# A change to a kernel

A Trainium2 kernel in Tile. Each change is traced through the code before it is run; then its result is given, and at the end why.

## The inputs

From the reference program:

~~~python
D_MODEL = 1024
BATCH = 1
SEQ = 512
DEPTH = 1
GRID_W = 64
CTX_LEN = 256
EPS = 1e-6
N_MOD = 6
SSD_EXPAND = 2
D_SSD = SSD_EXPAND * D_MODEL
SSD_HEADDIM = 64
SSD_HEADS = D_SSD // SSD_HEADDIM
SSD_GROUPS = 4
SSD_HPG = SSD_HEADS // SSD_GROUPS
SSD_STATE = 128
SSD_CONV = 3
SSD_CHUNK = 128
D_BC = SSD_GROUPS * SSD_STATE
D_XBC = D_SSD + 2 * D_BC
DT_MIN = 1e-3
DT_MAX = 1e-1
ATT_HEADS = 16
ATT_KV_HEADS = 4
ATT_GROUP = ATT_HEADS // ATT_KV_HEADS
ATT_HEADDIM = 64
WINDOW = 128
ATT_BLOCK = 128
D_Q = ATT_HEADS * ATT_HEADDIM
D_KV = ATT_KV_HEADS * ATT_HEADDIM
ROPE_BASE = 10000.0
D_FF = 2816
FFN_CONV = 3
N_BRANCH = 2
Z0 = 0
XBC0 = Z0 + D_SSD
DT0 = XBC0 + D_XBC
Q0 = DT0 + 2 * SSD_HEADS
K0 = Q0 + D_Q
V0 = K0 + D_KV
G0 = V0 + D_KV
D_IN = G0 + N_BRANCH * D_MODEL
kernel_name = 'hybrid_ssd_swa_convffn_dit_block'
_drawn_inputs = setup_inputs
def setup_inputs(seed: int = 0) -> dict:
    key = jax.random.key(seed)
    ks = jax.random.split(key, 24)
    f32 = jnp.float32
    def nrm(k, shape, scale):
        return jax.random.normal(k, shape, f32) * scale
    dt0 = jnp.exp(jax.random.uniform(ks[10], (DEPTH, 2, SSD_HEADS), f32,
                                     math.log(DT_MIN), math.log(DT_MAX)))
    return {
        'x': nrm(ks[0], (BATCH, SEQ, D_MODEL), 1.0),
        'c': nrm(ks[1], (BATCH, D_MODEL), 1.0),
        'ctx': nrm(ks[2], (BATCH, CTX_LEN, D_MODEL), 1.0),
        'c_ctx': nrm(ks[3], (D_MODEL,), 1.0),
        'w_mod': nrm(ks[4], (DEPTH, D_MODEL, N_MOD * D_MODEL), 0.5 * D_MODEL ** -0.5),
        'b_mod': nrm(ks[5], (DEPTH, N_MOD * D_MODEL), 0.01),
        'norm1_g': 1.0 + nrm(ks[6], (DEPTH, D_MODEL), 0.05),
        'norm2_g': 1.0 + nrm(ks[7], (DEPTH, D_MODEL), 0.05),
        'w_in': nrm(ks[8], (DEPTH, D_MODEL, D_IN), D_MODEL ** -0.5),
        'ssd_conv_w': nrm(ks[9], (DEPTH, SSD_CONV, D_XBC), SSD_CONV ** -0.5),
        'ssd_conv_b': nrm(ks[11], (DEPTH, D_XBC), 0.01),
        'ssd_dt_bias': dt0 + jnp.log(-jnp.expm1(-dt0)),
        'ssd_a_log': jnp.log(jax.random.uniform(ks[12], (DEPTH, 2, SSD_HEADS), f32, 1.0, 16.0)),
        'ssd_d': 1.0 + nrm(ks[13], (DEPTH, SSD_HEADS), 0.1),
        'ssd_norm_g': 1.0 + nrm(ks[14], (DEPTH, D_SSD), 0.05),
        'w_o_ssd': nrm(ks[15], (DEPTH, D_SSD, D_MODEL), D_SSD ** -0.5),
        'w_o_att': nrm(ks[16], (DEPTH, D_Q, D_MODEL), D_Q ** -0.5),
        'att_sink': nrm(ks[17], (DEPTH, ATT_HEADS), 0.5),
        'w_out': nrm(ks[18], (DEPTH, D_MODEL, D_MODEL), D_MODEL ** -0.5),
        'w_up': nrm(ks[19], (DEPTH, D_MODEL, 2 * D_FF), D_MODEL ** -0.5),
        'ffn_conv_w': nrm(ks[20], (DEPTH, FFN_CONV, 2 * D_FF), FFN_CONV ** -0.5),
        'ffn_conv_b': nrm(ks[21], (DEPTH, 2 * D_FF), 0.01),
        'w_down': nrm(ks[22], (DEPTH, D_FF, D_MODEL), D_FF ** -0.5),
        'final_g': 1.0 + nrm(ks[23], (D_MODEL,), 0.05),
    }
def setup_inputs(seed=0):
    import zlib
    import numpy as np
    out = dict(_drawn_inputs(seed))
    spreads = {}
    factors = {'ctx': 3.87,
     'b_mod': 5.243,
     'norm1_g': 4.355,
     'norm2_g': 3.575,
     'ssd_conv_b': 23.441,
     'ssd_d': 55.552,
     'ssd_norm_g': 6.632,
     'att_sink': 8.0,
     'ffn_conv_b': 8.0}
    for name, (base, spread) in spreads.items():
        noise = np.random.default_rng([zlib.crc32(name.encode()), seed]).standard_normal(out[name].shape)
        drawn = base * np.exp(spread * noise) if base else spread * noise
        out[name] = __import__('jax').numpy.asarray(drawn.astype(out[name].dtype))
    for name, factor in factors.items():
        out[name] = (out[name] * factor).astype(out[name].dtype)
    return out
~~~

## The kernel

This version passes the check below. Parts that the changes do not touch are left out, as marked.

~~~python
from contextlib import ExitStack
import numpy as np
import concourse.bass as bass
import concourse.tile as tile
from concourse import bacc, bass_utils, mybir
from concourse._compat import with_exitstack
F32 = mybir.dt.float32
F32R = mybir.dt.float32r
U8 = mybir.dt.uint8
AF = mybir.ActivationFunctionType
ALU = mybir.AluOpType
AX = mybir.AxisListType
PSUM = bass.MemoryType.PSUM
DRAM = bass.MemoryType.DRAM
P = 128
D = 1024
L = 512
# ... lines 18 to 65 left out
):
    nc = tc.nc
    V, S, G, T = nc.vector, nc.scalar, nc.gpsimd, nc.tensor
    cpool = ctx.enter_context(tc.tile_pool(name="cpool", bufs=1))
# ... lines 70 to 72 left out
    dpool = ctx.enter_context(tc.tile_pool(name="dpool", bufs=1, space=DRAM))
# ... lines 74 to 86 left out
    def dump(name, ap):
        if dbg is not None and name in dbg:
            nc.sync.dma_start(dbg[name], ap)
    def accb():
        return bank("acc")
    def misb():
        return bank("mis")
# ... lines 94 to 97 left out
    for i, n in enumerate((3, 3, 2)):
# ... lines 99 to 148 left out
    def weave(a, b):
        r, n, m = [], len(a), len(b)
        for i in range(n):
            r.append(a[i])
            r += b[i * m // n : (i + 1) * m // n]
        return r
    BETWEEN = []
    def gemm(targets, w, nk=KT, m=P, k0=0, first=True, last=True, ks=None):
        hi, lo = w
        for k in range(nk) if ks is None else ks:
# ... lines 159 to 165 left out
            if BETWEEN and k % 3 == 1:
                BETWEEN.pop(0)()
    ident = cpool.tile([P, P], F32, name="ident")
# ... lines 169 to 185 left out
    zs_d = dpool.tile([16, P, L], F32, name="zs_d")
# ... lines 187 to 195 left out
    def rms_sums(ps, part, nblk, c, first, last, late=False):
        for i in range(nblk):
# ... lines 198 to 201 left out
            if i == 0 and late:
                tc.keep_in_program_order(m)
    def rms_root(ps, nblk, eps):
# ... lines 205 to 207 left out
        G.tensor_tensor(rs[:, :nblk], ms[:, :nblk], phalf[:, :nblk], ALU.pow)
        return rs
    def rms_spread(rs, nblk, late=False, new=None):
        pb = (new or misb)()
        for i in range(nblk):
            m = T.transpose(pb[:, i * P : (i + 1) * P], rs[:, i : i + 1].to_broadcast([P, P]), ident)
            if i == 0 and late:
                tc.keep_in_program_order(m)
# ... lines 216 to 218 left out
    def rms_sums_of(parts, nblk, c, eps, new=None, late=False):
        ps = (new or misb)()
        for n, part in enumerate(parts):
            rms_sums(ps, part, nblk, c, n == 0, n == len(parts) - 1, late)
        return rms_root(ps, nblk, eps)
    def rms_scale(parts, nblk, c, eps, new=None):
        return rms_spread(rms_sums_of(parts, nblk, c, eps, new), nblk, new=new)
# ... lines 226 to 229 left out
    class Plan:
# ... lines 231 to 234 left out
        def add(self, name, engine, cost, needs, rank, emit, whole=True, load=0.11, late=False):
            self.atoms[name] = dict(
                name=name, engine=engine, cost=cost, needs=needs, rank=rank, emit=emit, whole=whole, load=load,
                late=late, start=None,
            )
        def order(self, free, done=(), bus=0.0):
            atoms, NEXT = self.atoms, self.NEXT
            todo = {e: sorted((a for a in atoms.values() if a["engine"] == e), key=lambda a: a["rank"]) for e in NEXT}
            left = {e: sum(not a["late"] for a in q) for e, q in todo.items()}
            free, last, order = {**dict.fromkeys(NEXT, 0.0), **free}, dict.fromkeys(NEXT, (0.0, True)), []
            for n in done:
# ... lines 246 to 249 left out
                order.append(a)
# ... lines 251 to 267 left out
            while any(todo.values()):
                best = None
                for e, q in todo.items():
                    one = None
                    for a in q[:1] if e == "SP" else q:
                        if a["late"] and left[e]:
# ... lines 274 to 293 left out
                left[e] -= not a["late"]
                order.append(a)
# ... lines 296 to 311 left out
    with tc.tile_pool(name="spool", bufs=1) as sp:
# ... lines 313 to 320 left out
        G.memset(csil32, 0.0)
        G.memset(s32, 0.0)
        G.memset(phalf, -0.5)
        G.memset(rmsc[:, 0:1], 1.0 / D)
        G.memset(rmsc[:, 1:2], 0.5 / D)
        V.memset(ones, 1.0)
        S.activation(csil, ccs, AF.Tanh, scale=0.5)
# ... lines 328 to 332 left out
        pg = [misb() for _ in range(NG)]
        def tables():
            V.tensor_reduce(sel2, ident.rearrange("p (g i) -> p i g", g=4)[:, 0:2, :], axis=AX.X, op=ALU.add)
            V.tensor_copy(sel4, ident.rearrange("p (g i) -> p g i", g=4)[:, :, 0])
# ... lines 337 to 350 left out
        def load_atom(name, kb, emit, needs=()):
            atom(name, "SP", kb / 381.0, list(needs), len(loads), emit)
            loads.append(name)
# ... lines 354 to 371 left out
        def load_vec():
            nc.sync.dma_start(vec, vecs)
            nc.sync.dma_start(ident, ident_d)
# ... lines 375 to 388 left out
        def mod_rows(j, u):
            w = mod_raw.pop(2 * j + u)
            for k in range(4):
                z = slice(32 * k, 32 * k + 32)
# ... lines 393 to 408 left out
        def x_high(j):
            hi_[j] = sp.tile([P, L], F32R, tag="ah", name="ah", bufs=2)
            S.activation(hi_[j], xs_[:, j, :], AF.Copy, scale=a1[:, j, 0:1])
# ... lines 412 to 431 left out
        def product2(n, k, t):
# ... lines 433 to 435 left out
            part(B_[n, "g"], ("G", n), 3 * KT, w, (hlh[:, k, :], hll[:, k, :]), t)
# ... lines 437 to 452 left out
        def root(x, n):
            B_["r" + x] = cpool.tile([P, 4], F32, tag="rs", name="rs", bufs=2)
            G.tensor_tensor(B_["r" + x][:, :n], B_["m" + x][:, :n], phalf[:, :n], ALU.pow)
# ... lines 456 to 467 left out
        def bias_put():
            for v, n in ((0, 3), (1, 2)):
                S.activation(gb[:, v : v + 2 * n - 1 : 2], pbias[:, 256 + 3 * v : 256 + 3 * v + n], AF.Copy, scale=0.5)
        def gate(i):
            t = tmp("tb")
            S.activation(t, pg[i], AF.Tanh, scale=0.5, bias=gb[:, i : i + 1])
            nc.sync.dma_start(ts_d[i], t)
# ... lines 475 to 534 left out
        for x, q, n, add, R in (("l", ssq, 4, "ad7", 400), ("c", cq, 2, "ac7", 760)):
# ... lines 536 to 540 left out
        for i in range(NG):
# ... lines 542 to 544 left out
            atom("g%d" % i, "ACT", 0.69, needs, 850 + i, lambda i=i: gate(i))
# ... lines 546 to 552 left out
        for n in range(2):
            for j in range(KT):
                x = ("hi", "lo") if j >= NU else ("hh", "hl")
                for t in range(3):
                    needs = [("kh", "kh", "kl")[t] + str(n), x[t == 1] + str(j)]
                    R = 1000 + 100 * (1 - n) + (j - NU) % KT * 3 + t
                    atom("G%d.%d.%d" % (n, j, t), "PE", 0.2275, needs, R, lambda n=n, j=j, t=t: product2(n, j, t))
# ... lines 560 to 563 left out
    dump("h", raw(hlh[:, 0, :]))
    def z_step(i):
        def fn(w):
# ... lines 567 to 569 left out
            S.activation(t, ps, AF.Tanh, scale=0.5)
            o = tmp("te")
            V.scalar_tensor_tensor(o, t, 1.0, ps, ALU.add, ALU.mult)
            nc.sync.dma_start(zs_d[i], o)
        return [("z", i)], fn
    def g_step(i):
        def fn(w):
# ... lines 577 to 579 left out
            S.activation(t, ps, AF.Tanh, scale=0.5)
# ... lines 581 to 583 left out
    def m_step(i):
        cg, kk = i // 4, i % 4
        def fn(r):
# ... lines 587 to 596 left out
            if kk == 3:
                ps = misb()
                for c in range(4):
                    T.transpose(ps[:, c * P : (c + 1) * P], acc[:, c * P : (c + 1) * P], ident)
                z = slice(4 * cg, 4 * cg + 4)
# ... lines 602 to 614 left out
    def rope_swap(ps, sw, i, scale):
        d, s = ((0, 32), (32, 0), (64, 96), (96, 64))[i]
        S.activation(sw[d : d + 32, :], ps[s : s + 32, :], AF.Copy, scale=scale)
    def rope_cos(ps, scale):
        r = tmp("tb")
        V.scalar_tensor_tensor(r, ps, scale, cosb, ALU.mult, ALU.mult)
# ... lines 621 to 624 left out
    def rope(ps, scale):
        sw = tmp("ta")
        for i in range(4):
            rope_swap(ps, sw, i, scale)
        r = rope_cos(ps, scale)
# ... lines 630 to 640 left out
    KL, KC = slice(0, L), slice(L, 768)
    def k_step(t):
        def fn(w, r=None):
# ... lines 644 to 650 left out
            S.activation(rc[:, :LC], pc[:, :LC], AF.Copy, scale=-0.125)
# ... lines 652 to 671 left out
    def v_step(*w):
        pos = [misb() for _ in range(5)] + [accb()]
        for k in range(KT):
            wh, wl = (z[:, (k % 3) * 320 : (k % 3 + 1) * 320] for z in w[k // 3])
            for t, po in enumerate(pos):
                hh, hl, c0 = (hlh, hll, t) if t < 4 else (hch, hcl, t - 4)
                c, o = slice(c0 * P, (c0 + 1) * P), po[:, 0:320]
# ... lines 679 to 682 left out
        for t, po in enumerate(pos):
# ... lines 684 to 701 left out
    def block_atoms(n, turned):
# ... lines 703 to 705 left out
        parts = (con, lat) if b == 3 else (lat, con)
        cols = parts[0] + parts[1]
# ... lines 708 to 712 left out
        def score(i):
# ... lines 714 to 719 left out
            for z in parts:
                for v, k in enumerate((khi, klo)):
# ... lines 722 to 726 left out
        def least(i):
            h = 4 * j + i
            p = d["p"][i] = a2p.tile([P, 640], F32, tag="p", name="p", bufs=NP_)
            V.tensor_tensor_reduce(
                p[:, :w], d["ps"][i][:, o0 : o0 + w], m, op0=ALU.add, op1=ALU.min, scale=1.0,
                scalar=nsink[:, h : h + 1], accum_out=d["mneg"][:, i : i + 1],
            )
        def exps(i):
            p = d["p"][i][:, :w]
            S.activation(p, p, AF.Exp, bias=d["mneg"][:, i : i + 1], scale=-1.0, accum_out=d["den"][:, i : i + 1])
# ... lines 737 to 742 left out
        def norm(i):
            p, e = d["p"][i][:, :w], d["es"][:, i : i + 1]
            if i % 2:
                S.activation(p, p, AF.Copy, scale=e)
            else:
                V.tensor_scalar(p, p, e, None, ALU.mult)
        def turn(x, i):
            if x not in d["pt"]:
                d["pt"][x] = bank("pt")
            T.transpose(d["pt"][x][:, i * P : (i + 1) * P], d["p"][i][:, x * P : (x + 1) * P], ident)
# ... lines 753 to 767 left out
        def out_sum():
# ... lines 769 to 774 left out
            if n == 3:
                dump("att", att[:, 0, :])
        def of(k, back):
            return divmod(k - back, 4) if k >= back else None
        for i in range(4):
# ... lines 780 to 785 left out
            if k >= NP_:
                f, g = of(k, NP_)
                needs.append("T%d.%d.%d" % (f, (3, 4, 4, 3)[f % 4], g))
# ... lines 789 to 796 left out
        for x in range(c):
            g, nx = len(turned), "%d.%d" % (n, x)
            turned.append(nx)
# ... lines 800 to 813 left out
    def product_atoms(g, key, accs):
# ... lines 815 to 827 left out
        def high():
            if g + 1 < len(BESIDE):
                RAW.append(load_raw(BESIDE[g + 1]))
# ... lines 831 to 835 left out
        def rope_part(f):
            scale = -0.125 if kind == "k" else 1.0
            if f == "ctx":
                d["rc"] = tmp("te")
                S.activation(d["rc"][:, :LC], d["pc"][:, :LC], AF.Copy, scale=scale)
            elif f == 0:
                d["sw"] = tmp("ta")
            if f in range(4):
                rope_swap(d["ps"], d["sw"], f, scale)
            elif f == "cos":
                d["rp"] = rope_cos(d["ps"], scale)
# ... lines 847 to 860 left out
        def gate():
            d["t"] = tmp("tb")
            S.activation(d["t"], d["ps"], AF.Tanh, scale=0.5)
        def gate_put():
            o = tmp("te")
            V.scalar_tensor_tensor(o, d["t"], 1.0, d["ps"], ALU.add, ALU.mult)
            nc.sync.dma_start(zs_d[t], o)
        last, late = "G%s.7" % G_, g >= OLD
        was = ["G%d.7" % (g - 2)] if g > 1 else []
        rw = R - 2e6 if g != 1 else -500
        atom("w" + G_, "ACT", 1.05, was, rw, high, late=g > OLD)
        atom("v" + G_, "DVE", 1.225, ["w" + G_], rw, low, late=g > OLD)
        ks = range(-4 if kind == "k" else 0, 8)
        for k in ks:
            needs = ["v" + G_]
            if k > ks[0]:
                needs.append("G%s.%d" % (G_, k - 1))
            elif g:
                needs.append("G%d.%d" % (g - 1, 5 if BESIDE[g - 1][0] == kind == "oa" else 7))
            if k in (0, -4):
                needs += accs[-2] if len(accs) > 1 else []
                accs.append(["tc"] if k else [a + G_ for a in {"z": "u", "oa": "t"}.get(kind, "tx")])
            if kind == "oa":
                needs += ["al%d" % k]
            atom("G%s.%d" % (G_, k), "PE", 0.681 if k >= 0 else 0.722, needs, R + k, lambda k=k: piece(k), late=late)
        was = [{"z": "u", "oa": "t"}.get(BESIDE[g - 2][0], "z") + "%d" % (g - 2)] if g > 1 else []
        if kind == "oa":
            atom("t" + G_, "ACT", 0.6, [last] + was, R - 2e6, put, late=late)
            return
        if kind == "z":
            atom("t" + G_, "ACT", 0.6, [last] + was, R - 2e6, gate, late=late)
            atom("u" + G_, "DVE", 0.69, ["t" + G_], R - 2e6, gate_put, late=late)
# ... lines 893 to 896 left out
        if kind == "k":
            atom("tc", "ACT", 0.38, ["G%s.-1" % G_], R - 2e6, lambda: rope_part("ctx"))
# ... lines 899 to 908 left out
    def turn_atoms():
        d = {}
        def turn(t0, t1):
            d[t0] = bank("pt")
            for t in range(t0, t1):
                T.transpose(d[t0][:64, (t - t0) * P : (t - t0 + 1) * P], F["steps"][:, t * 64 : (t + 1) * 64], ident)
# ... lines 915 to 918 left out
        for i, z in enumerate(((0, 4), (4, 6))):
# ... lines 920 to 922 left out
    def tables():
        d, prev = {}, []
        def op(name, engine, cost, fn, needs=None, rank=2e7):
            atom("D" + name, engine, cost, ["D" + n for n in (prev[-1:] if needs is None else needs)], rank, fn, late=True)
            prev.append(name)
# ... lines 928 to 951 left out
        def recip(i):
            z = slice(128 * i, 128 * i + 128)
            V.reciprocal(d["u2"][:, z], d["u2"][:, z])
        def scan(i, c):
            r, z = slice(64 * i, 64 * i + 64), slice(c * P, (c + 1) * P)
# ... lines 957 to 960 left out
        def ends(a):
            cs3 = d["cs"].rearrange("p (c t) -> p c t", t=P)
            V.tensor_copy(d["tt"][64 * a : 64 * a + 64, :], cs3[64 * a : 64 * a + 64, :, 0 if a else P - 1])
            for x in range(2):
                (r0, r1), n = rows(a, x), 128 if x else 384
                z = slice(32 * a, 32 * a + 32)
# ... lines 967 to 981 left out
        op("3", "ACT", 0.5, act("e", "e", AF.Exp, scale=-1.0))
# ... lines 983 to 1012 left out
    def table_turns(d, turned):
        def turn(n, m):
            d["p" + n] = bank("pt")
            for c in range(3):
                T.transpose(
                    d["p" + n][:, c * m : (c + 1) * m], d[n][P - m :, c * P : (c + 1) * P], ident[P - m :, P - m :]
                )
        def put(n, o):
# ... lines 1021 to 1024 left out
            for i, z in enumerate(o()):
# ... lines 1026 to 1029 left out
        ):
            g = len(turned)
            turned.append("D" + n)
            atom("TD" + n, "PE", 0.33, ["D" + x, "l" + turned[g - 3]], -1.0, lambda n=n, m=m: turn(n, m), load=0.055, late=True)
            atom("lD" + n, "ACT", 0.6, ["TD" + n], -1.0, lambda n=n, o=o: put(n, o), late=True)
# ... lines 1035 to 1052 left out
    OLD = len(BESIDE)
# ... lines 1054 to 1061 left out
    for g, key in enumerate(BESIDE):
# ... lines 1063 to 1065 left out
    RAW.append(load_raw(BESIDE[0]))
    bpool, epool = ExitStack(), ExitStack()
    with tc.manual_schedule(engines={mybir.EngineType.PE, mybir.EngineType.Activation, mybir.EngineType.DVE}):
        for a in order:
            if not a["late"]:
# ... lines 1071 to 1079 left out
        for a in order:
            if a["late"]:
# ... lines 1082 to 1086 left out
    zp = zpool.enter_context(tc.tile_pool(name="zpool", bufs=1, side="right", reuse_waits="tile"))
    bp = bpool.enter_context(tc.tile_pool(name="bpool", bufs=1, reuse_waits="tile"))
    def conv_half(ps, n, base_w, base_b, i, stride, o):
        S.activation(o[:, :n], ps[:, :n], AF.Identity, scale=hcol(base_w, stride + i), bias=hcol(base_b, i))
# ... lines 1091 to 1106 left out
    def turn(n=None):
        for t, n_, put in TURN[:n]:
            ps = misb()
            for c in range(n_):
                T.transpose(ps[:, c * P : (c + 1) * P], t[:, c * P : (c + 1) * P], ident)
            put(ps)
        del TURN[:n]
    def proj_steps(g):
        d = GR[g]
        def b_fn(w):
            d["xs"] = bp.tile([P, 4, 512], F32, tag="xs", name="xs", bufs=2)
            d["xsc"] = bp.tile([P, 2, 512], F32, tag="xsc", name="xsc", bufs=1)
            d["Bkc"] = bp.tile([P, 2, P], F32, tag="Bkc", name="Bkc", bufs=2)
            d["Bk"] = bp.tile([P, 4, P], F32, tag="Bk", name="Bk", bufs=2)
            d["BT"] = bp.tile([P, L], F32, tag="BT", name="BT", bufs=2)
# ... lines 1122 to 1128 left out
            for t, n, k in ((d["BT"], 4, d["Bk"]), (BTc, 2, d["Bkc"])):
                TURN.append((t, n, lambda ps, n=n, k=k: S.copy(flat(k), ps[:, : n * P])))
        def c_fn(w):
            d["CT"] = bp.tile([P, L], F32, tag="CT", name="CT", bufs=2)
            pl = accb()
            gemm([LAT(pl)], w)
            turn()
            conv_silu(pl, L, 20 + g, d["CT"])
        def x_fn(ct, w):
            i = 4 * g + ct
            pl, pc = accb(), accb()
            gemm([LAT(pl)], w)
            turn()
            gemm([CTX(pc)], w)
            for pp, n, dst in ((pl, L, d["xs"]), (pc, LC, d["xsc"])):
                xl = tmp("tc")
                conv_silu(pp, n, i, xl)
                TURN.append(
                    (
                        xl,
                        n // P,
                        lambda ps, n=n, dst=dst: S.copy(
                            dst[:, :, ct * P : (ct + 1) * P], ps[:, :n].rearrange("p (a b) -> p a b", b=P)
                        ),
                    )
                )
        r = [([("x", 16 + g)], b_fn), ([("x", 20 + g)], c_fn)]
        for ct in range(4):
            r.append(([("x", 4 * g + ct)], lambda w, ct=ct: x_fn(ct, w)))
        return r
    SQUARES = []
    def square(last=False):
        yz = SQUARES.pop(0)
        if "ssq" not in F:
            F["ssq"] = True
            tc.keep_in_program_order(S.activation(ssq, yz, AF.Square))
        else:
            sq = tmp("ta") if last else zp.tile([P, 512], F32, tag="th", name="sq", bufs=1)
            tc.keep_in_program_order(S.activation(sq, yz, AF.Square))
            G.tensor_tensor(ssq, ssq, sq, ALU.add)
    def ssd_steps(g):
        d = GR[g]
        def weigh(x, c, w):
            xw = bp.tile([P, 512], F32, tag="xw", name="xw", bufs=2)
            V.tensor_tensor(h8(xw), h8(x[:, c, :]), bc64(w), ALU.mult)
            return xw
        def new_state(dr):
            return bp.tile([P, 512], F32, tag="st%d" % dr, name="st", bufs=4 if dr else 2)
        def weigh_in(dr, c):
            return weigh(d["xs"], c, TD[:, c, dr, 8 * g : 8 * g + 8])
        def advance(s, dr, c, xw):
            z0 = 32 * dr + 8 * g
            ps = misb()
            T.matmul(ps, d["Bk"][:, c, :], xw, start=True, stop=True)
            n = new_state(dr)
            G.tensor_tensor(h8(n), h8(s), bc64(eT[:, z0 : z0 + 8, c]), ALU.mult)
            V.tensor_tensor(n, n, ps, ALU.add)
            return n
        def states():
            d["Sb"] = [None] * 4
            def weigh_ctx(dr):
                d["xw"] = [weigh(d["xsc"], c, TD[:, 4 + c, dr, 8 * g : 8 * g + 8]) for c in range(2)]
            def sum_ctx(dr):
                ps = misb()
                for c in range(2):
                    T.matmul(ps, d["Bkc"][:, c, :], d["xw"][c], start=c == 0, stop=c == 1)
                n = new_state(dr)
                S.copy(n, ps)
                if dr:
                    d["Sb"][3] = n
                else:
                    d["Sf"] = n
            def first():
                weigh_ctx(1)
            BETWEEN.extend([lambda: turn(1), turn])
            def second():
                sum_ctx(1)
                weigh_ctx(0)
            def third():
                sum_ctx(0)
                d["xw"] = weigh_in(1, 3)
            def back(c):
                d["Sb"][c - 1] = advance(d["Sb"][c], 1, c, d["xw"])
# ... lines 1212 to 1218 stand in the diff
            fb = []
            for dr in range(2):
                f = bp.tile([P, 8, P], F32, tag="fb", name="fb", bufs=4)
                a = bass.AP(
                    tensor=cs_d.tensor, offset=cs_d.offset + (32 * dr + 8 * g) * L + c * P, ap=[[0, P], [L, 8], [1, P]]
                )
                nc.sync.dma_start(f, a)
                fb.append(f)
            cb = misb()
# ... lines 1228 to 1236 stand in the diff
            d["E"], d["coef"] = [], coef
            for q in range(2):
                E = bp.tile([P, 4, P], F32, tag="E", name="E", bufs=3)
                eb = misb()
                F4 = fb[0][:, 4 * q : 4 * q + 4, :]
                for u in range(4):
                    h = 8 * g + 4 * q + u
                    e0 = S.activation(E[:, u, :], F4[:, u, :], AF.Identity, bias=TX[:, c, 0, h : h + 1])
                    if u == 0 and c:
                        tc.keep_in_program_order(e0)
                    S.activation(eb[:, u * P : (u + 1) * P], fb[1][:, 4 * q + u, :], AF.Identity, bias=TX[:, c, 1, h : h + 1])
                V.copy_predicated(E, sel.unsqueeze(1).to_broadcast([P, 4, P]), eb.rearrange("p (h l) -> p h l", h=4))
                S.activation(flat(E), flat(E), AF.Exp)
# ... lines 1250 to 1256 stand in the diff
                ps = misb()
                T.matmul(ps, d["CT"][:, tok], s, start=True, stop=True)
                t = tmp("te")
                V.tensor_tensor(h8(t), h8(ps), bc64(TU[:, c, dr, 8 * g : 8 * g + 8]), ALU.mult)
# ... lines 1261 to 1297 stand in the diff
    for g in range(4):
        s = ssd_steps(g)
        f = fill[n2 + g : n2 + 1 + g]
        b = proj_steps(g + 1) if g < 3 else fill[n2 + 4 : n3]
        m = msteps[2 * g : 2 * g + 2]
        prog += s[0:1] + f + b[0:1] + s[1:2] + m[0:1] + b[1:2]
        for c in range(4):
            prog += s[2 + 2 * c : 4 + 2 * c] if c < 3 else s[8:9]
            prog += b[2 + c : 3 + c]
            if c == 1:
                prog += b[6:]
            if c == 1:
                prog += m[1:2]
        prog += s[9:10]
    run(prog)
    bpool.close()
    c1pool = ExitStack()
    cp = c1pool.enter_context(tc.tile_pool(name="c1pool", bufs=1, reuse_waits="tile"))
    ldt = [cp.tile([P, L], F32, name="ld%d" % i) for i in range(3)]
    yh, yl = [None] * 4, [None] * 4
    for i, n in ((0, "h"), (3, "h"), (0, "l"), (1, "h"), (1, "l"), (2, "h"), (2, "l"), (3, "l")):
        (yh if n == "h" else yl)[i] = cp.tile([P, 4, L], F32R, name="y%s%d" % (n, i))
    def y_split(ks):
        for k in ks:
            t = tmp("ta" if k < 3 else "tc") if k < 5 else ldt[k % 3] if k % 6 < 3 else cp.tile([P, L], F32, tag="ld", name="ld", bufs=3)
            nc.sync.dma_start(t, yz_d[k])
            h, l = yh[k // 4][:, k % 4, :], yl[k // 4][:, k % 4, :]
            S.activation(h, t, AF.Copy, scale=col(V_SG, k))
            V.scalar_tensor_tensor(l, t, col(V_SG, k), raw(h), ALU.mult, ALU.subtract)
    mh = hpool.tile([P, 8, L], F32R, tag="hlh", name="mh")
    ml = hpool.tile([P, 8, L], F32R, tag="hll", name="ml")
    def merge_rows(o):
        ld = []
        for i, s in enumerate((ts_d, ta_d, ao_d)):
            t = ldt[i] if o % 2 else cp.tile([P, L], F32, tag="ld", name="ld", bufs=3)
            nc.sync.dma_start(t, s[o])
            ld.append(t)
        return ld
    def gates(ts, ta, ao):
        V.scalar_tensor_tensor(ao, ta, 1.0, ao, ALU.add, ALU.mult)
        V.scalar_tensor_tensor(ts, ts, 1.0, F["rs"], ALU.add, ALU.mult)
    def merge(ps, ts, ta, ao, o):
        if o < 2:
            gates(ts, ta, ao)
        u = tmp("tb")
        V.tensor_tensor(u, ps, ts, ALU.mult)
        V.tensor_tensor(u, u, ao, ALU.add)
        S.copy(mh[:, o, :], u)
        V.tensor_tensor(ml[:, o, :], u, raw(mh[:, o, :]), ALU.subtract)
        if o == 0:
            dump("merged", u)
    ELSEWHERE["os", 2] = lambda: tuple(yh[3][:, i : i + 2, :].rearrange("p a b -> p (a b)") for i in (0, 2))
    def os_first(x):
        def fn(*w):
            if x == 0:
                F["os"] = accb(), accb()
            else:
                rows = [merge_rows(o) for o in range(2)]
            first = [(0, o, range(4)) for o in range(2)] if x else [(0, o, (k,)) for o, k in zip((0, 0, 0, 1, 1, 0, 1, 1), (0, 1, 2, 0, 1, 3, 2, 3))]
            with tc.manual_schedule(engines={mybir.EngineType.PE}):
                for u, o, ks in first + [(1, o, (k,)) for o in range(2) for k in range(4, 8)]:
                    u += 2 * x
                    gemm([(F["os"][o], yh[u], yl[u])], w[o], k0=-4 * (u % 2), first=u == 0, last=u == 3, ks=ks)
                    if u == 2 and o and ks[-1] == 3:
                        F["rm"] = rms_sums_of([ssq], 4, 1, 4.0 * EPS)
                    elif x and o and ks == (5,):
                        F["rs"] = in_sbuf(rms_spread(F["rm"], 4), 4, "r_s")
            if x:
                for o, r in enumerate(rows):
                    merge(F["os"][o], *r, o)
        return [("os", x), ("os", 2 + x)], fn
    def os_step(o):
        def fn(w0, w1):
            ts, ta, ao = merge_rows(o)
            gates(ts, ta, ao)
            ps = accb()
            for u in range(4):
                gemm([(ps, yh[u], yl[u])], (w0, w1)[u // 2], k0=-4 * (u % 2), first=u == 0, last=u == 3, ks=range(4 * (u % 2), 4 * (u % 2) + 4))
            merge(ps, ts, ta, ao, o)
        return [("os", 2 * o), ("os", 2 * o + 1)], fn
# ... lines 1378 to 1384 left out
    HALF = [slice(0, HL), slice(HL, L)]
# ... lines 1386 to 1392 left out
    def half_gemm(ps, xh, xl, z, w, m, k0, nk, after={}):
        wh, wl = w
        for k in range(m):
            n, c = k0 + k, slice(k * P, (k + 1) * P)
# ... lines 1397 to 1404 left out
    def half_squares(parts):
        r = []
        for n, x in enumerate(parts):
            r.append(tmp("te" if n > 1 else "tc")[:, :HL])
            S.activation(r[-1], x, AF.Square)
        return r
    def half_root(pf, sqs, u):
        for n, sq in enumerate(sqs):
# ... lines 1413 to 1433 left out
    def out_last(*w):
        xt = [cp.tile([P, L], F32, tag="ld", name="ld", bufs=3) for _ in range(3)]
        for i, o in enumerate((5, 6, 7)):
            nc.sync.dma_start(xt[i], xT[o // 2, :, (o % 2) * L : (o % 2 + 1) * L])
        pf = F["pf"] = misb()
# ... lines 1439 to 1441 left out
        def spread():
            F["r2"].append(rms_spread(F["rs2"], 2))
        with tc.manual_schedule(engines={mybir.EngineType.PE}):
            for u, z in enumerate(HALF):
# ... lines 1446 to 1457 left out
    def norm2_k(k, u):
# ... lines 1459 to 1462 left out
        if k % 2:
            t = tmp("ta")[:, :HL]
            S.activation(t, xr, AF.Identity, bias=s)
            G.tensor_tensor(h2l[:, k, z], t, raw(h2h[:, k, z]), ALU.subtract)
# ... lines 1467 to 1480 left out
    def up_second(a, pb, t):
        b = tmp("tc")
        i = NFF + t
        S.activation(b, pb, AF.Identity, scale=col(V_FW, 44 + i), bias=col(V_FB, i))
# ... lines 1485 to 1492 left out
    def up_step(t):
        def fn(wa, wb):
            pa, pb = accb(), accb()
            if t == 0:
                with tc.manual_schedule(engines={mybir.EngineType.PE}):
                    def product(ps, w, k, u):
                        c, z, st, en = slice(k * P, (k + 1) * P), HALF[u], u == 0 and k == 0, k == KT - 1
# ... lines 1500 to 1504 left out
                    for k in range(KT):
# ... lines 1506 to 1508 left out
                        if k == 5:
                            F["r2"].append(rms_spread(F["rs2"], 2))
# ... lines 1511 to 1533 left out
    def down_last(*w):
        pf = misb()
# ... lines 1536 to 1538 left out
        def finish(u):
# ... lines 1540 to 1544 left out
            for i, cs in enumerate(((0, 1), (2, 3), (4, 5), (6, 7))):
                for c in cs:
                    x = x1[c // 4][:, c % 4, z]
                    if u and c in scaled:
                        G.tensor_tensor(x, scaled[c], r3s, ALU.mult)
# ... lines 1550 to 1566 left out
        for i, c in enumerate((4, 5)):
            scaled[c] = tmp("te")[:, :HL]
            S.activation(scaled[c], x1[1][:, c % 4, HALF[1]], AF.Copy, scale=col(V_FG, c))
        ps = [accb(), accb()]
# ... lines 1571 to 1670 left out
~~~

## The check

Each version is built for the chip and then run in the instruction-level simulator with its race detector on. The run must end, and the outputs must be finite and agree with the reference within bounds. A version can fail by a data race, a semaphore race, a deadlock, NaN or inf, wrong values, a read of memory that it has not written, or a refusal by the build. The simulator fills memory that was never written with NaN and refuses most reads of bytes that still belong to an earlier tile. Tile gives a tile its slot at its first write; tiles of one tag take their slots in the order in which the code first writes them, while other ready work may be reordered; a deadlock over slots is found when the kernel is built. The race detector takes semaphore waits and drains, with what follows from them, as order. Queue order serves between TensorE's matmuls and transposes, except in the row-tile case below; on another engine it does not order a compute instruction's write after an earlier compute instruction's read, whatever the distance. It also counts as data races, when nothing orders them, two engines on one PSUM bank and 32-partition quadrant, reads included; two matmuls from different row tiles of one tiling mode into one bank and quadrant; and two Pool instructions in which different Q7 cores both read or both write the same 16 partitions, the cores being counted from each operand's start partition. A wait on an engine's compute instruction covers its earlier compute instructions. Most reads of SBUF or PSUM bytes last written under another tensor's name are refused, padding included.

## Change 1, to the kernel above

~~~diff
--- before.py
+++ after.py
@@ -1212,7 +1212,9 @@
                 if c > 1:
                     d["xw"] = weigh_in(1, c - 1)
             BETWEEN.extend([first, second, third] + [lambda c=c: back(c) for c in (3, 2, 1)])
-            d["y"] = bp.tile([P, 4, 512], F32, tag="y", name="y", bufs=1)
+            zt = d["zt"] = zp.tile([P, 4, L], F32, tag="zs", name="zs", bufs=2)
+            for ct in range(4):
+                nc.sync.dma_start(zt[:, ct, :], zs_d[4 * g + ct])
         def chunk_in(c):
             for _ in range(min(c, 1) + c // 3 if g else 0):
                 square()
@@ -1228,9 +1230,8 @@
             tok = slice(c * P, (c + 1) * P)
             T.matmul(cb[:, :P], d["BT"][:, tok], d["CT"][:, tok], start=True, stop=True)
             cbd = bp.tile([P, 1], F32, tag="cbd", name="cbd", bufs=2)
-            junk = bp.tile([P, P], F32, tag="junk", name="junk", bufs=1)
             V.tensor_tensor_reduce(
-                junk, cb[:, :P], ident, op0=ALU.mult, op1=ALU.add, scale=1.0, scalar=0.0, accum_out=cbd
+                cb[:, P : 2 * P], cb[:, :P], ident, op0=ALU.mult, op1=ALU.add, scale=1.0, scalar=0.0, accum_out=cbd
             )
             coef = bp.tile([P, 8], F32, tag="coef", name="coef", bufs=2)
             V.scalar_tensor_tensor(coef, TT[:, c, 8 * g : 8 * g + 8], cbd, bcs[:, 8 * g : 8 * g + 8], ALU.mult, ALU.add)
@@ -1250,7 +1251,7 @@
                 V.tensor_tensor(E, E, cb[:, :P].unsqueeze(1).to_broadcast([P, 4, P]), ALU.mult)
                 d["E"].append(E)
         def chunk_out(c):
-            xs, y, coef = d["xs"], d["y"], d["coef"]
+            xs, coef, E = d["xs"], d["coef"], d["E"]
             tok = slice(c * P, (c + 1) * P)
             parts = []
             for dr, s in ((0, d["Sf"]), (1, d["Sb"][c])):
@@ -1261,37 +1262,31 @@
                 parts.append(t)
             yd = misb()
             for h in range(8):
-                T.matmul(
-                    yd[:, h * 64 : (h + 1) * 64], d["E"][h // 4][:, h % 4, :], xs[:, c, h * 64 : (h + 1) * 64],
-                    start=True, stop=True,
-                )
+                o = yd[64 * (h % 2) : 64 * (h % 2) + 64, (h // 2) * P : (h // 2 + 1) * P]
+                T.matmul(o, xs[:, c, h * 64 : (h + 1) * 64], E[h // 4][:, h % 4, :], start=h < 2, stop=False)
             dx = bp.tile([P, 512], F32, tag="tf", name="dx", bufs=1)
             G.tensor_tensor(h8(dx), h8(xs[:, c, :]), bc64(coef), ALU.mult)
             G.tensor_tensor(dx, dx, parts[1], ALU.add)
-            G.tensor_tensor(dx, dx, parts[0], ALU.add)
-            V.tensor_tensor(y[:, c, :], yd, dx, ALU.add)
+            y = parts[0]
+            G.tensor_tensor(y, dx, y, ALU.add)
             if c < 3:
                 d["Sf"] = advance(d["Sf"], 0, c, weigh_in(0, c))
-        def gate_rows():
+            def late():
+                for ct in range(4):
+                    z = slice(ct * P, (ct + 1) * P)
+                    tc.keep_in_program_order(T.matmul(yd[:, z], y[:, z], ident, start=False, stop=ct == 3, is_transpose=True))
+                z = d["zt"][:, :, tok]
+                V.tensor_tensor(z, yd.rearrange("p (a t) -> p a t", a=4), z, ALU.mult)
+            assert not BETWEEN
+            BETWEEN.extend([lambda: None] * 1 + [late])
+        def gate():
             for ct in range(4):
-                zt = zp.tile([P, L], F32, tag="zs", name="zs", bufs=4)
-                nc.sync.dma_start(zt, zs_d[4 * g + ct])
-                d.setdefault("zt", []).append(zt)
-        def gate():
-            y = d["y"]
-            if g == 0:
-                dump("y", y[:, 1, :])
-            for ct, yz in enumerate(d["zt"]):
-                ps = misb()
-                for c in range(4):
-                    T.transpose(ps[:, c * P : (c + 1) * P], y[:, c, ct * P : (ct + 1) * P], ident)
-                V.tensor_tensor(yz, ps, yz, ALU.mult)
+                yz = d["zt"][:, ct, :]
                 nc.sync.dma_start(yz_d[4 * g + ct], yz)
                 SQUARES.append(yz)
         r = [([], states)]
         for c in range(4):
             r += [([], lambda c=c: chunk_in(c)), ([], lambda c=c: chunk_out(c))]
-        r[7] = [], lambda f=r[7][1]: (gate_rows(), f())
         return r + [([], gate)]
     msteps = [m_step(i) for i in range(32)]
     prog = proj_steps(0)
~~~

### Trace

1. Diff walk.
- `states`: drops `y` (tag "y", 1 buf, bp). Adds `zt` [P, 4, L], tag "zs", 2 bufs, zp, filled by four DMAs from `zs_d[4g+ct]`.
- `chunk_in`: drops `junk`. The reduce writes its elementwise result to `cb[:, P:2P]`, a PSUM bank from `misb`.
- `chunk_out`, product: operands swapped, outputs are [64, 128] blocks of `yd`, `start=h < 2`, `stop=False`.
- `chunk_out`, sum: `y` is now `parts[0]`, a "te" tile, summed in place on Pool.
- `late`: four accumulating transposes into `yd`, then a DVE multiply into `zt[:, :, tok]`. It is queued through `BETWEEN` after one empty entry, behind an assert.
- `gate`: only stores slices to `yz_d` and appends them to `SQUARES`. `gate_rows` and the dump of "y" go.

2. Head layout. Old: `yd[l, 64h+d]` = sum over s of E[s,l]·xs[s,d]. New: lhsT is xs [128, 64] and rhs is E [128, 128], so the output is [d, l]. h=0 goes to partitions 0-63, columns 0-127; h=1 to 64-127, columns 0-127; h=5 to 64-127, columns 256-383; h=7 to 64-127, columns 384-511. Channel 64h+d equals 128(h//2)+64(h%2)+d, hence block ct=h//2 and the matching partition. `y[:, z].T` for ct has the same channels down and tokens across. The layouts agree.

3. Are the written bits right? h=0 with start clears the bank on quadrants 0 and 1, and h=1 clears quadrants 2 and 3, as the Trainium skill's PSUM page gives for a first_mm matmul. h=2 to 7 find clear bits in new columns and overwrite. Every column of all four quadrants is then set, so a transpose with `start=False` should add. The page says 1- and 2-byte transposes never accumulate; these are F32, for which it states no such exception and says that the bit is set. With data and identity as operands the result is y.T added to yd.

4. Could h=2 be issued before h=0 or h=1 and lose its bits? All eight products write one bank of one tile, `yd`, and Tile gives two TensorE instructions there queue order, in code order. h=0..3 share `E[0]` and the same xs; h=4..7 need `E[1]`, whose exp and multiply come later in the code. The late transposes read `y` and overlap all blocks; `keep_in_program_order` is also put on them.

5. Tiles of the array: K is 128 for all products and transposes, so there is one row tile; output starts 0 and 64 select column tiles. The row-tile collision does not arise. DVE reads `yd` only after the transposes it depends on by overlap.

6. The reduce into `cb[:, P:2P]`: F32, 4-byte writes, allowed for VectorE. PSUM inputs: one (`cb[:, :P]`), `ident` is SBUF. Nobody reads columns 128-255. The output is disjoint from every read of `cb[:, :P]`. The tile's matmul writes first and the reduce depends on it. The gate multiply has one PSUM input as well.

7. Does the assert hold? `gemm` over k=0..7 pops at 1, 4, 7: three each. `states` queues 2+3+3 = 8. For g<3: the fill step pops 3; `b_fn`'s gemm calls are left out, though it fills both BT (latent) and BTc (context); `c_fn` pops 3. If the fill and `b_fn` amount to at least two gemms, 9 or more pops occur before chunk_out(0). For g=3, the fill plus b[0] plus b[1] give 9 if each is a full gemm. The composition of `fill` is left out.
After chunk_out(c), two entries wait and `b[2+c]` follows, popping empty at k=1 and `late` at k=4. So chunk_out(c+1) sees an empty list.

8. Is late(3) run before `gate`? The order is s[8] (chunk_out(3)), b[5], s[9] (gate). For g<3 `proj_steps` has 2+4 = 6 entries, so b[5] exists, an `x_fn` with two gemms. For g=3, `prog += b[6:]` is empty in every other group, which implies that the fill slice is longer than six. So b[5] exists there, and gate reads multiplied rows.

9. Closures: `late` takes `yd`, `y`, `tok` from its own call of `chunk_out`; `E` is captured before chunk_in(c+1) resets `d["E"]`. `d["zt"]` belongs to group g. The `z` inside `late` is local.

10. Slots. "te": parts of chunk_out(c) take two, and y lives to `late`. Between them stand advance, chunk_in(c+1) and the start of a gemm; the printed ones allocate no "te". Part tiles of chunk_out(c+1) come after late(c). "mis": `v_step` takes five at once, so five slots are likely here too. While `yd` is held, advance's `ps`, `cb` and two `eb` are taken, and each is released without `late`. x_fn's `turn()` comes after the first gemm, hence after `late`. No cycle.
"zs": two slots. zt(g) waits for zt(g-2), whose store is issued in gate(g-2) and whose four squares run in chunk_in 1, 2, 3 of g-1 (1+1+2), all before states(g).

11. `zs_d` reads move from chunk_in(3) to `states` of the same group. Do all four rows have writers earlier in the code? z rows come from BESIDE groups or from `z_step`. The list `fill` and `n2` are left out. Were a row's `z_step` at fill[n2+g] or later, the load would read unwritten DRAM. The printed lines do not show such a placement. This is the riskiest moved read.

12. Space. zp gains 16384-8192 = 8192 bytes; bp loses 8192+512 = 8704. During bp the sum falls. c1pool prints 6144+65536+6144 = 77824. Printed bp was 16384+4096+2048+4096+4096+4096+4096+4096+8192+8192+512+16384+6144+2048 = 84480, plus the small cbd and coef, and perhaps BTc's 1024. If zp stays open beside c1pool, the sum there grows to 77824+8192 = 86016, against about 84.6 to 85.7 thousand for the printed bp before. Where zp closes, and the margin, are left out.

13. Pool sum: `G.tensor_tensor(y, dx, y)` is all SBUF, same partitions per core, and its inputs are from DVE and Pool with tracked dependencies. Stores in `gate` wait on the DVE multiplies of all four tok slices. `SQUARES` receives [P, 512] slices, and `square` accepts them.

14. Weighing: layout, bits, pops and slots close. Open are the earlier `zs_d` read (G or E if unwritten) and the space of step 12 (H). None is shown to fail. The riskiest new access is the accumulating transpose onto `yd`, closed by `start=h < 2` covering both partition halves before any addition. The forecast is a pass.

Verdict before the run: it passes the check (chance of passing: 71 in 100).

### Result

The version passed the check.

## Why change 1 passed

A near version was refused by the build:

~~~text
ValueError: Not enough space for pool "bpool" with 76.625 kb per partition, max_allocated=0 in MemoryType.SB. There was 76.21875 kb per partition left
  Pool allocated at kernel.py:1088
  line 1662, in kernel: tile_hybrid_layer(tc, out=out, **aps)
~~~

From that version to this one:

~~~diff
--- before.py
+++ after.py
@@ -1231,7 +1231,6 @@
             T.matmul(cb[:, :P], d["BT"][:, tok], d["CT"][:, tok], start=True, stop=True)
             cbd = bp.tile([P, 1], F32, tag="cbd", name="cbd", bufs=2)
-            junk = bp.tile([P, P], F32, tag="junk", name="junk", bufs=1)
             V.tensor_tensor_reduce(
-                junk, cb[:, :P], ident, op0=ALU.mult, op1=ALU.add, scale=1.0, scalar=0.0, accum_out=cbd
+                cb[:, P : 2 * P], cb[:, :P], ident, op0=ALU.mult, op1=ALU.add, scale=1.0, scalar=0.0, accum_out=cbd
             )
             coef = bp.tile([P, 8], F32, tag="coef", name="coef", bufs=2)
@@ -1239,5 +1238,5 @@
             d["E"], d["coef"] = [], coef
             for q in range(2):
-                E = bp.tile([P, 4, P], F32, tag="E", name="E", bufs=4)
+                E = bp.tile([P, 4, P], F32, tag="E", name="E", bufs=3)
                 eb = misb()
                 F4 = fb[0][:, 4 * q : 4 * q + 4, :]
@@ -1262,4 +1261,8 @@
                 V.tensor_tensor(h8(t), h8(ps), bc64(TU[:, c, dr, 8 * g : 8 * g + 8]), ALU.mult)
                 parts.append(t)
+            yd = misb()
+            for h in range(8):
+                o = yd[64 * (h % 2) : 64 * (h % 2) + 64, (h // 2) * P : (h // 2 + 1) * P]
+                T.matmul(o, xs[:, c, h * 64 : (h + 1) * 64], E[h // 4][:, h % 4, :], start=h < 2, stop=False)
             dx = bp.tile([P, 512], F32, tag="tf", name="dx", bufs=1)
             G.tensor_tensor(h8(dx), h8(xs[:, c, :]), bc64(coef), ALU.mult)
@@ -1270,12 +1273,9 @@
                 d["Sf"] = advance(d["Sf"], 0, c, weigh_in(0, c))
             def late():
-                ps = misb()
                 for ct in range(4):
-                    tc.keep_in_program_order(T.transpose(ps[:, ct * P : (ct + 1) * P], y[:, ct * P : (ct + 1) * P], ident))
-                for h in range(8):
-                    o = ps[64 * (h % 2) : 64 * (h % 2) + 64, (h // 2) * P : (h // 2 + 1) * P]
-                    T.matmul(o, xs[:, c, h * 64 : (h + 1) * 64], E[h // 4][:, h % 4, :], start=False, stop=True)
+                    z = slice(ct * P, (ct + 1) * P)
+                    tc.keep_in_program_order(T.matmul(yd[:, z], y[:, z], ident, start=False, stop=ct == 3, is_transpose=True))
                 z = d["zt"][:, :, tok]
-                V.tensor_tensor(z, ps.rearrange("p (a t) -> p a t", a=4), z, ALU.mult)
+                V.tensor_tensor(z, yd.rearrange("p (a t) -> p a t", a=4), z, ALU.mult)
             assert not BETWEEN
             BETWEEN.extend([lambda: None] * 1 + [late])
~~~

The tightest place for this change is SBUF beside `zs`, which goes from 4 × 2048 to 2 × 8192 bytes in `zp`. The rule comes from the message: a pool must fit in what is left per partition.

The near version needed 76.625 kb (78464 bytes) for `bpool` and had 76.21875 kb (78048), so it was 416 bytes short. It kept `junk` (512 bytes) and `tag="E"` with `bufs=4` (4 × 2048). This version drops `junk` and has `bufs=3`: 78464 − 512 − 2048 = 75904 bytes, leaving 2144. Removing `junk` alone would have left 96 (not run). The reduce writes `cb[:, P : 2 * P]` instead, columns nobody reads.

Three `E` slots suffice here, where the eight products stand in `chunk_out`, before `late`. In the near version `late` read both `E` tiles of chunk c after `chunk_in(c+1)` had allocated two more. Three slots there would have left the second `E` tile of `chunk_in(c+1)` waiting for `late` (not run).

The early products need `yd` to keep its sum. `start=h < 2` clears quadrants 0-1 and 2-3 once. Later heads overwrite their own columns, and the F32 transposes with `start=False` add, by the PSUM page's written-bit rule. That page states no add for an F32 transpose in particular. The simulator's values agree; the chip was not run.

The trace in hindsight. The forecast was right. Steps 2 and 3 decided it: layout and written bits recount correctly.

Step 12 adds up: 84480 bytes before the change, 75776 after it. The near message gives 75904, and the 128 over fit two padded slots each of `cbd` and `coef`, so `BTc` is likely elsewhere. Step 12 left the margin open; it was 2144 bytes for `bpool`. It never tested three `E` slots, the point of moving the products.

Steps 7, 8, 11 and 12 rested on left-out lines, and step 8 guessed the fill length. The pass settles the assert, the `zs_d` read and the space.

To carry over. When work is deferred past the next step's allocations, count which tiles the deferred closure still reads, and add the pool in bytes with those slots. When products are issued early into a bank that later adds, check that `start` clears each quadrant only once, before any sum there.
